# A change to a kernel

A Trainium2 kernel in raw Bass. Each change is traced through the code before it is run; then its result is given, and at the end why.

## The inputs

From the reference program:

~~~python
D_MODEL = 2048
BATCH = 1
SEQ = 512
DEPTH = 1
DEC_BATCH = 8
DEC_SEQ = 16
PAST_LEN = 256
CHUNK = 64
GLA_HEADS = 4
GLA_DK = D_MODEL // 2
GLA_DV = D_MODEL
GLA_DK_HEAD = GLA_DK // GLA_HEADS
GLA_DV_HEAD = GLA_DV // GLA_HEADS
GLA_GATE_RANK = 16
GLA_GATE_NORM = 16.0
CONV_CH = D_MODEL // 2
CONV_WIDTH = 31
PEER_HEADS = 8
PEER_NKEYS = 128
PEER_EXPERTS = PEER_NKEYS * PEER_NKEYS
PEER_DQ = 256
PEER_DQ_HALF = PEER_DQ // 2
PEER_TOPK = 16
PEER_BLOCK = 128
EPS = 1e-6
IN_WIDTHS = (GLA_DK, GLA_DK, GLA_DV, GLA_DV, GLA_GATE_RANK, 2 * CONV_CH, D_MODEL, D_MODEL)
D_IN = GLA_DK * 2 + GLA_DV * 2 + GLA_GATE_RANK + 2 * CONV_CH + 2 * D_MODEL
kernel_name = 'hybrid_gla_conformer_peer_stream_step'
_drawn_inputs = setup_inputs
def setup_inputs(seed: int = 0) -> dict:
    key = jax.random.key(seed)
    ks = jax.random.split(key, 32)
    D = D_MODEL
    L = DEPTH
    def nrm(k, shape, s):
        return jax.random.normal(k, shape, jnp.float32) * s
    return {
        'x_prompt': nrm(ks[0], (BATCH, SEQ, D), 1.0),
        'x_sample': nrm(ks[1], (DEC_BATCH, DEC_SEQ, D), 1.0),
        'state_gla': nrm(ks[2], (L, DEC_BATCH, GLA_HEADS, GLA_DK_HEAD, GLA_DV_HEAD), 0.1),
        'cache_conv': nrm(ks[3], (L, DEC_BATCH, CONV_WIDTH - 1, CONV_CH), 0.5),
        'c_prompt': nrm(ks[4], (BATCH, D), 1.0),
        'c_sample': nrm(ks[5], (DEC_BATCH, D), 1.0),
        'w_ada': nrm(ks[6], (L, D, 6 * D), 0.5 * D ** -0.5),
        'b_ada': nrm(ks[7], (L, 6 * D), 0.02),
        'g_pre_mix': 1.0 + nrm(ks[8], (L, D), 0.02),
        'g_post_mix': 1.0 + nrm(ks[9], (L, D), 0.02),
        'w_in': nrm(ks[10], (L, D, D_IN), D ** -0.5),
        'w_alpha_up': nrm(ks[11], (L, GLA_GATE_RANK, GLA_DK), GLA_GATE_RANK ** -0.5),
        'b_alpha': nrm(ks[12], (L, GLA_DK), 0.1),
        'g_gla_out': 1.0 + nrm(ks[13], (L, GLA_DV_HEAD), 0.02),
        'w_gla_o': nrm(ks[14], (L, GLA_DV, D), GLA_DV ** -0.5),
        'w_dw': nrm(ks[15], (L, CONV_WIDTH, CONV_CH), CONV_WIDTH ** -0.5),
        'b_dw': nrm(ks[16], (L, CONV_CH), 0.02),
        'g_conv_ln': 1.0 + nrm(ks[17], (L, CONV_CH), 0.02),
        'b_conv_ln': nrm(ks[18], (L, CONV_CH), 0.02),
        'w_conv_o': nrm(ks[19], (L, CONV_CH, D), CONV_CH ** -0.5),
        'w_out': nrm(ks[20], (L, D, D), D ** -0.5),
        'g_pre_ffn': 1.0 + nrm(ks[21], (L, D), 0.02),
        'g_post_ffn': 1.0 + nrm(ks[22], (L, D), 0.02),
        'w_pq': nrm(ks[23], (L, D, PEER_HEADS * PEER_DQ), D ** -0.5),
        'k_sub1': nrm(ks[24], (L, PEER_NKEYS, PEER_DQ_HALF), PEER_DQ_HALF ** -0.5),
        'k_sub2': nrm(ks[25], (L, PEER_NKEYS, PEER_DQ_HALF), PEER_DQ_HALF ** -0.5),
        'u_exp': nrm(ks[26], (L, PEER_EXPERTS, D), D ** -0.5),
        'v_exp': nrm(ks[27], (L, PEER_EXPERTS, D), 0.25),
    }
def setup_inputs(seed=0):
    import zlib
    import numpy as np
    out = dict(_drawn_inputs(seed))
    spreads = {}
    factors = {'g_gla_out': 2.719, 'b_conv_ln': 2.904, 'g_post_ffn': 8.0}
    for name, (base, spread) in spreads.items():
        noise = np.random.default_rng([zlib.crc32(name.encode()), seed]).standard_normal(out[name].shape)
        drawn = base * np.exp(spread * noise) if base else spread * noise
        out[name] = __import__('jax').numpy.asarray(drawn.astype(out[name].dtype))
    for name, factor in factors.items():
        out[name] = (out[name] * factor).astype(out[name].dtype)
    return out
~~~

## The kernel

This version passes the check below. Parts that the changes do not touch are left out, as marked.

~~~python
# ... lines 1 to 4 stand in the diff
from concourse import mybir
F32 = mybir.dt.float32
F32R = mybir.dt.float32r
U32 = mybir.dt.uint32
ALU = mybir.AluOpType
ACT = mybir.ActivationFunctionType
AX = mybir.AxisListType
P = 128
D = 2048
NP_TOK = 512
STREAMS = 8
ST_TOK = 16
NTOK = NP_TOK + STREAMS * ST_TOK
TT = NTOK // P
TP = NP_TOK // P
KD = D // P
# ... lines 21 to 32 left out
PH = 8
NKEY = 128
TOPK = 16
SLOTS = PH * TOPK
# ... lines 37 to 47 left out
K_ID, K_CUMP, K_RESTP, K_CUMS, K_RESTS, K_ONES, K_TRI, K_IOTA = (P * n for n in range(8))
# ... lines 49 to 51 left out
K_END = K_TOK + TT
ND = 3
DN = ND * P
GT = tuple(range(ND, TT))
UNIT = 1024
RAW = 6
# ... lines 58 to 77 left out
class Link:
    def __init__(self, eng, sem):
        self.eng, self.sem, self.base, self.n = eng, sem, 0, 0
    def mark(self, ins):
        ins.then_inc(self.sem, 1)
        self.n += 1
        return ins
    def sync(self, back=0):
        self.eng.wait_ge(self.sem, self.base + (self.n - back))
    def enter(self, i, per):
        self.outer, self.before = (self.base, self.n), self.base + self.n
# ... lines 89 to 97 left out
def _build(nc, a, stack):
    stage_sems = []
    def sem(name):
        stage_sems.append(nc.alloc_semaphore(name))
        return stage_sems[-1]
    @contextmanager
    def stage():
        before = len(stage_sems)
# ... lines 106 to 110 left out
    def dram(name, shape, dt=F32):
        return nc.dram_tensor(name, shape, dt).ap()
    def sb(st, name, shape, dt=F32):
        return st.enter_context(nc.sbuf_tensor(name, shape, dt))
# ... lines 115 to 121 left out
    d_x2, d_h2 = (dram(n, (NTOK, D)) for n in ("d_x2", "d_h2"))
    d_decay = dram("d_decay", (P, DK // P, 2 * TP + STREAMS))
    d_w = dram("d_w", (NKEY, P, DN))
    d_f3 = dram("d_f3", (P, D))
    d_post = d_mod[:, 5 * D:6 * D]
    kc_at = -(-nc.sbuf_base // 32) * 32
    kc = sb(stack, "kc", [P, K_END])
    area = -(-nc.sbuf_base // 32) * 32
    sb(stack, "act_area", [P, 2 * TT * KD * P])
    half = 4 * TT * KD * P
    act_hi = nc.alloc_sbuf_tensor_at("act_hi", [P, TT, KD, P], F32R, offset=area)
    act_lo = nc.alloc_sbuf_tensor_at("act_lo", [P, TT, KD, P], F32R, offset=area + half)
# ... lines 134 to 139 left out
    ps = stack.enter_context(nc.psum_tensor("ps", [P, 8, NCOL], F32))
# ... lines 141 to 166 left out
    def split_lo(dve, c, q):
        dve.wait_ge(w_hi_done, c * QPC + (q + 1))
        dve.tensor_tensor(w_lo[:, q % 2], w_in_st[:, q], w_hi[:, q % 2].bitcast(F32),
                          ALU.subtract).then_inc(w_split, 1)
# ... lines 171 to 224 left out
    with stage() as (st, block):
# ... lines 226 to 258 left out
        def _(pool):
            pool.dma_start(kc[:], a["consts"]).then_inc(s_const, 16)
            pool.dma_start(mod[:], a["b_ada"].broadcast_to([NSEQ, 6 * D])).then_inc(s_b, 16)
            for t in range(TT):
                pool.dma_start(x_rows[:, t], a["x"][t * P:(t + 1) * P, :]).then_inc(x_in[t], 16)
            pool.dma_start(g9[:], a["g_pre_mix"].broadcast_to([NSEQ, D])).then_inc(s_g9, 16)
            pool.wait_ge(s_const, 16)
            pool.wait_ge(gain_done, 1)
            pool.dma_start(g9[:], a["g_post_mix"].broadcast_to([NSEQ, D])).then_inc(s_g9, 16)
            pool.wait_ge(mt_taken, 1)
            pool.wait_ge(xt_taken, GROUPS)
            for k in range(KD):
# ... lines 271 to 274 left out
                pool.tensor_tensor(rows_k, rows_k, by_stream[0], ALU.add).then_inc(h_sample, 1)
            for n, name in ((1, "g_pre_ffn"), (2, "g_post_ffn")):
                pool.wait_ge(gain_done, n + 1)
                pool.dma_start(g9[:], a[name].broadcast_to([NSEQ, D])).then_inc(s_g9, 16)
# ... lines 279 to 284 left out
        def _(act):
            act.sem_inc(w_split, QPC)
# ... lines 287 to 306 left out
            def affine(c, j):
# ... lines 308 to 317 left out
                else:
                    act.wait_ge(h_prompt, k + 1)
                    act.wait_ge(h_sample, 2 * k + 2)
                    act.activation(act_hi[:, :, k], x_t[:, :, k], ACT.Copy).then_inc(h_hi, 1)
# ... lines 322 to 468 left out
    ex = sb(ln_scope, "ex", [P, 3, TT, NCOL])
# ... lines 470 to 472 left out
    at = np.cumsum([0, NTOK, HIST + NP_TOK, STREAMS * (HIST + ST_TOK), NP_TOK, NTOK - NP_TOK, TAPS + 1]).tolist()
# ... lines 474 to 939 left out
    with stage() as (st, block):
# ... lines 941 to 1045 left out
        def _(pe):
# ... lines 1047 to 1055 left out
            def weights(T):
                pe.wait_ge(tr_taken, T + 1)
                if T > 0:
                    pe.wait_ge(at_taken, T)
                for k in range(2):
                    mm = pe.matmul(ps[:, 1, 0:P], k_t[:, T % 2, k], q_st[:, T % 2, k] if T % TT < TP else diag_s(k),
                                   start=k == 0, stop=k == 1)
                if T % TT < TP:
                    for k in range(2):
                        mm = pe.matmul(ps[:, 1, P:P + CHUNK], k_t[:, T % 2, k], q_in1[:, T % 2, k],
                                       start=k == 0, stop=k == 1)
                mm.then_inc(at_ready, 1)
# ... lines 1068 to 1229 left out
    NH = 2 * PH
    top_at = 229344 - 4 * (2 * TT - 3) * NH * TOPK
    top_all = nc.alloc_sbuf_tensor_at("top_all", [P, TT, NH, TOPK], F32, offset=top_at)
    topi_a = nc.alloc_sbuf_tensor_at("topi_a", [P, 3, NH, TOPK], U32, offset=kc_at + 4 * K_CUMP)
    topi_b = nc.alloc_sbuf_tensor_at("topi_b", [P, TT - 3, NH, TOPK], U32, offset=top_at + 4 * TT * NH * TOPK)
    topi_all = [topi_a[:, t] if t < 3 else topi_b[:, t - 3] for t in range(TT)]
    def mid_stage(c_y, g_y, c_m, g_m, c_p, g_p):
# ... lines 1237 to 1240 left out
        with stage() as (st, block):
# ... lines 1242 to 1336 left out
            def _(pe):
# ... lines 1338 to 1394 left out
                def beside(i, q, t):
# ... lines 1396 to 1423 left out
            def _(act):
# ... lines 1425 to 1437 left out
                def high_blocks(q):
                    act.wait_ge(y_kept, TT * (q + 1))
                    act.activation(act_hi[:, :, QK * q:QK * (q + 1)], y_t[:, :, QK * q:QK * (q + 1)], ACT.Copy).then_inc(k_hi, 1)
# ... lines 1441 to 1496 left out
                def high(k):
                    act.wait_ge(h_prompt, k + 1)
                    act.wait_ge(h_sample, 2 * k + 2)
                    act.activation(act_hi[:, :, k], turned2[:, :, k], ACT.Copy).then_inc(h_hi, 1)
# ... lines 1501 to 1565 left out
            def _(dve):
                lk = link(dve, "dve")
                def low_blocks(q):
                    dve.wait_ge(k_hi, q + 1)
                    dve.tensor_tensor(act_lo[:, :, QK * q:QK * (q + 1)], y_t[:, :, QK * q:QK * (q + 1)],
                                      act_hi[:, :, QK * q:QK * (q + 1)].bitcast(F32), ALU.subtract).then_inc(k_lo, 1)
                split_lo(dve, c_y, 0)
                for i in range(n_ch):
# ... lines 1574 to 1585 left out
                    for t in range(TT):
# ... lines 1587 to 1589 left out
                        dve.tensor_tensor(y_ob[t], y_gt[:, t], y_ob[t], ALU.add).then_inc(y_rows, 1)
# ... lines 1591 to 1595 left out
                def add_x(t):
                    at = slice(t, t + 1)
                    dve.tensor_reduce(ns[:, 7, at], sqs[:, t], AX.X, ALU.add).then_inc(v1_sum, 1)
                    dve.wait_ge(v1_sum, t + 1)
                    dve.tensor_scalar(ns[:, 0, at], ns[:, 7, at], 1.0 / D, EPS, ALU.mult, ALU.add).then_inc(v1_var, 1)
                    dve.wait_ge(bank_free, (g_m + n_ch) * TT + t + 1)
                    dve.wait_ge(v1_std, t + 1)
                    dve.reciprocal(ns[:, 2, at], ns[:, 1, at]).then_inc(v1_rstd, 1)
                    dve.wait_ge(v1_rstd, t + 1)
                    dve.wait_ge(x_in[t % 3], 16 * (t // 3) + 16)
                    dve.scalar_tensor_tensor(out=x2[:, t], in0=x2[:, t], scalar=ns[:, 2, at], in1=x_bufs[t % 3],
                                             op0=ALU.mult, op1=ALU.add).then_inc(x2_done, 1)
                def scale_x2(t):
                    at = slice(t, t + 1)
                    dve.wait_ge(v2_sq, t + 1)
                    dve.tensor_scalar(ns[:, 4, at], ns[:, 3, at], 1.0 / D, EPS, ALU.mult, ALU.add).then_inc(v2_var, 1)
                    dve.wait_ge(v2_std, t + 1)
                    dve.reciprocal(ns[:, 6, at], ns[:, 5, at]).then_inc(v2_rstd, 1)
                    dve.wait_ge(v2_rstd, t + 1)
                    dve.tensor_scalar(rows2[:, t], x2[:, t], ns[:, 6, at], None, ALU.mult).then_inc(scaled, 1)
                for i in range(n_ch):
                    for q in range(1, QPC):
                        split_lo(dve, c_m + i, q)
                        if i == 0 and q == 1:
                            for t in range(TT):
# ... lines 1621 to 1623 left out
                                dve.tensor_tensor(act_lo[:, t, 3 * QK:4 * QK].rearrange("p k n -> p (k n)"),
                                                  ps[:, 5 + G % 2], at.bitcast(F32), ALU.subtract).then_inc(y_lo, 1)
# ... lines 1626 to 1639 left out
                def shift(k):
# ... lines 1641 to 1646 left out
                    dve.tensor_tensor(rows_k, rows_k, by_stream[0], ALU.add).then_inc(h_sample, 1)
                def low(k):
                    dve.wait_ge(h_hi, k + 1)
                    dve.tensor_tensor(act_lo[:, :, k], turned2[:, :, k], act_hi[:, :, k].bitcast(F32),
                                      ALU.subtract).then_inc(h_lo, 1)
# ... lines 1652 to 1657 left out
                def row_step(i, m):
# ... lines 1659 to 1666 left out
                    else:
                        dve.wait_ge(rows_used, 2 * i + 1)
                        dve.tensor_tensor(x2[:, t], x2[:, t], grow, ALU.add).then_inc(rows_used, 1)
                        dve.wait_ge(rows_used, 2 * i + 2)
                        dve.sem_inc(row_h, 1)
                def lists(n):
                    i, t = divmod(n, TT)
                    dve.wait_ge(p_copied, n + 1)
                    for r in range(2):
                        eight = slice(8 * r, 8 * r + 8)
# ... lines 1677 to 1690 left out
                    dve.sem_inc(p_free, 1)
                def settle():
                    lk.sync()
                    dve.sem_inc(p_gate, 1)
# ... lines 1695 to 1713 left out
                    lists((n_ch - 1) * TT + t)
    n_ch = D // NCOL
    mid_stage(c_o0, g_o0, c_o0 + n_ch, g_o0 + n_ch, c_o0 + 2 * n_ch, g_o0 + 2 * n_ch)
    main_scope.close()
    idx_all = sb(stack, "idx_all", [P, TT * SLOTS + TOPK], U32)
    wt_all = sb(stack, "wt_all", [P, TT * SLOTS])
# ... lines 1720 to 1729 stand in the diff
    NH = 2 * PH
    NW = P // 4
    NQ = P // 8
    NC = 88
    RING1, RING2 = 4, 5
    half = 4 * TT * KD * P
    spare = 4 * ND * KD * P
# ... lines 1737 to 1739 left out
        who = table[Q % len(table)]
        return who, sum(table[n % len(table)] == who for n in range(Q + 1))
    at_sb = nc.alloc_sbuf_tensor_at
    one1 = at_sb("one1", [P, RING1, 8, P], F32, offset=area + spare)
    hot = at_sb("hot", [P, PH, TOPK, TOPK], F32, offset=area + half + spare)
    dist = at_sb("dist", [P, 8, P], F32, offset=area + half + spare + 4 * NH * P)
# ... lines 1746 to 1751 stand in the diff
        pos = sb(st, "pos", [P, PH, TOPK], U32)
        step1 = sb(st, "step1", [P, PH, TOPK])
        row0 = sb(st, "row0", [P, TOPK])
        sel = sb(st, "sel", [P, TT, 2, PH, TOPK])
        idf = sb(st, "idf", [P, PH, TOPK])
        ex_t = sb(st, "ex_t", [P, 2, PH, TOPK])
# ... lines 1758 to 1770 stand in the diff
            t, q = divmod(Q, NQ)
            if who == "dve":
                made = eng.tensor_tensor(one1[:, Q % RING1], iota.unsqueeze(1).broadcast_to([P, 8, P]),
                                         id_t[:, t % 2, 0, 8 * q:8 * q + 8].unsqueeze(2).broadcast_to([P, 8, P]),
                                         ALU.is_equal)
            else:
                for j in range(8):
                    n = 8 * q + j
                    made = eng.tensor_scalar(one1[:, Q % RING1, j], iota, id_t[:, t % 2, 0, n:n + 1], None, ALU.is_equal)
            made.then_inc(s_one1[who], 1)
        def second_hot(eng, who, Q):
            if Q >= RING2:
                eng.wait_ge(w_ready, 2 * (Q - RING2) + 2)
            t, q = divmod(Q, NQ)
            for j in range(8):
                n = 8 * q + j
                made = eng.tensor_scalar(one2[:, Q % RING2, j], iota, id_t[:, t % 2, 1, n:n + 1],
                                         id_t[:, t % 2, 2, n:n + 1], ALU.is_equal, ALU.mult)
            made.then_inc(s_one2[who], 1)
        @block.sync
        def _(sp):
            for i in range(EARLY):
                sp.dma_start(u_early[:, i], a["u_turned"][i // 2, :, i % 2 * UNIT:(i % 2 + 1) * UNIT]).then_inc(u_landed[i], 16)
            for t in range(ND):
                for h in range(2):
# ... lines 1796 to 1803 stand in the diff
                pool.wait_ge(id_taken, t + 1)
                for q in range(NQ):
                    Q = t * NQ + q
                    if makers(SECOND_BY, Q)[0] == "pool":
                        second_hot(pool, "pool", Q)
                    if makers(FIRST_BY, Q)[0] == "pool":
                        first_hot(pool, "pool", Q)
        @block.tensor
        def _(pe):
            def turn_ids(t):
# ... lines 1814 to 1816 left out
                for n in range(3):
                    src = sel[:, t, n].rearrange("p h k -> p (h k)") if n < 2 else wt_all[:, t * SLOTS:(t + 1) * SLOTS]
                    mm = pe.transpose(ps[:, 5, n * P:(n + 1) * P], src, ident)
                mm.then_inc(id_ready, 1)
            def spread(t, q):
# ... lines 1822 to 1826 left out
                for h in range(2):
                    G = 2 * Q + h
                    if G >= 2:
                        pe.wait_ge(w_taken, G - 1)
# ... lines 1831 to 1833 left out
                    mm.then_inc(w_ready, 1)
# ... lines 1835 to 1839 left out
        def _(act):
            def weights(t):
                act.wait_ge(s_ex, t + 1)
                act.activation(ex_t[:, 1], ex_t[:, 0], ACT.Exp).then_inc(s_exd, 1)
            def near(t, q):
# ... lines 1845 to 1855 left out
                if Q >= RING1:
                    act.wait_ge(w_ready, 2 * (Q - RING1) + 2)
                act.activation(one1[:, Q % RING1], dist[:], ACT.Relu, scale=-1.0, bias=1.0).then_inc(s_one1["act"], 1)
            def take(t, g):
                G = t * NW + g
                act.wait_ge(w_ready, G + 1)
                h, n0 = 4 * g // (P // 2), 4 * g % (P // 2)
                if t > 0 and n0 == 0:
                    act.wait_ge(w_out[h], 16 * t)
                act.activation(w_buf[:, h, :, n0:n0 + 4], ps[:, 6 + G % 2].rearrange("p (n c) -> p c n", n=4),
                               ACT.Copy).then_inc(w_taken, 1)
            weights(0)
            for t in range(ND):
# ... lines 1869 to 1871 left out
                for q in range(NQ):
                    near(t, q)
                    if q > 0:
                        take(t, 2 * q - 2)
                        take(t, 2 * q - 1)
                    if q == 10:
# ... lines 1878 to 1884 stand in the diff
            lk.mark(dve.memset(idx_all[:, TT * SLOTS:], 0))
            equal = iter(())
            def extra(count=1):
                for Q in itertools.islice(equal, count):
                    t, q = divmod(Q, NQ)
                    if q == 0:
                        dve.wait_ge(id_taken, t + 1)
                    if makers(FIRST_BY, Q)[0] == "dve":
                        first_hot(dve, "dve", Q)
                    if makers(SECOND_BY, Q)[0] == "dve":
                        second_hot(dve, "dve", Q)
            def settle():
# ... lines 1897 to 1986 stand in the diff
    NG = len(GT)
    NS = NG * SLOTS
    LAG = 10
    LAGV = 4
    RUN = 4
    SWAPS = NKEY // RUN
    DEPTH = 4
    RING = 3
    NB = 8
    C_HI, C_LO, GWR = 5, 6, 3
    STEPS = NKEY + LAGV
    VSTEPS = 2 * NKEY
    N = 4 * NKEY
    BANKS = 2 * ND
    at_sb = nc.alloc_sbuf_tensor_at
    h_row = at_sb("h_row", [P, D], F32, offset=area + spare)
    acc = at_sb("acc", [P, D], F32, offset=area + spare + 4 * D)
    coefs = area + half + spare
    gob = at_sb("gob", [P, C_LO, DN], F32, offset=coefs)
    c_lo = at_sb("cx_lo", [P, C_LO, DN], F32R, offset=coefs)
    gwr = at_sb("gwr", [P, GWR, DN], F32, offset=coefs + 4 * C_LO * DN)
# ... lines 2008 to 2019 left out
    def u_item(n, j):
        return 2 * n + j + 2 * max(0, n - LAGV)
    def v_item(v):
        n = LAGV + v // 2
        return 2 * min(n + 1, NKEY) + 2 * (n - LAGV) + v % 2
# ... lines 2025 to 2030 left out
    events = []
    for s in range(NS):
        events.append(("dot", s))
        if s >= LAG:
            events.append(("add", s - LAG))
# ... lines 2036 to 2054 stand in the diff
        st_in = u_landed
        hi_done, lo_done, pe_used = sem("x_hidone"), sem("x_lodone"), sem("x_peused")
        gelu_done, gw_done = sem("x_gelu"), sem("x_gwdone")
        gwr_in = [sem(f"x_gwr{n}") for n in range(GWR)]
        chi_done, clo_done = sem("x_chi"), sem("x_clo")
        ev_done = sem("x_ev")
        h_in, f3_out, f3_in = [sem(f"x_h{g}") for g in range(NG)], sem("x_f3out"), sem("x_f3in")
        u_in = [sem(f"u_in{n}") for n in range(RING)]
        v_in = [sem(f"v_in{n}") for n in range(RING)]
# ... lines 2064 to 2066 left out
        s_sq, s_st, s_ms, s_sd, s_rs, s_f, y_done, s_y = (
            sem("x_" + n) for n in ("sq", "st", "ms", "sd", "rs", "f", "y", "out"))
        order = [TP, GT[0], *range(ND)]
        x_rows = [None] * TT
        for i, t in enumerate(order):
            x_rows[t] = x_more[:, i] if i < ND else u_ring[:, (NS - RING + i - ND) % RING]
        tile_done = sem("x_tiledone")
        @block.sync
        def _(sp):
            def load_item(i, src):
                if i < EARLY:
                    return
                if i >= RAW:
                    sp.wait_ge(pe_used, i - RAW + 1)
                sp.dma_start(stg[i % RAW], src).then_inc(st_in[i % RAW], 16)
# ... lines 2082 to 2096 stand in the diff
            for i, t in enumerate(order):
                if i >= ND:
                    sp.wait_ge(dotted, NS - RING + i - ND + 1)
                    sp.dma_start(x_rows[t], d_x2[t * P:(t + 1) * P, :]).then_inc(x_in[t], 16)
            for i, t in enumerate(order[:-1]):
                sp.wait_ge(y_done, i + 1)
                sp.dma_start(a["out_y"][t * P:(t + 1) * P, :], x_rows[t]).then_inc(s_y, 16)
            t = order[-1]
            for c in range(2):
                side = slice(c * UNIT, (c + 1) * UNIT)
                sp.wait_ge(y_done, TT + c)
                sp.dma_start(a["out_y"][t * P:(t + 1) * P, side], x_rows[t][:, side]).then_inc(s_y, 16)
            sp.wait_ge(s_y, 16 * (TT + 1))
        @block.gpsimd
        def _(pool):
            def fetch(ring, table, s, arrived):
                col = GT[s // SLOTS] * SLOTS + s % SLOTS
                pool.indirect_dma_start(
# ... lines 2115 to 2121 stand in the diff
                    pool.wait_ge(dotted, s + 1)
                    if s == SLOTS - 1:
                        pool.dma_start(h_row[:], d_h2[GT[1] * P:(GT[1] + 1) * P, :]).then_inc(h_in[1], 16)
                    fetch(u_ring, "u_exp", s + RING, u_in)
                if s < RING:
                    fetch(v_ring, "v_exp", s, v_in)
                if s >= LAG:
                    pool.wait_ge(added, s - LAG + 1)
                    if s - LAG == SLOTS - 1:
                        pool.dma_start(d_f3, acc[:]).then_inc(f3_out, 16)
                    fetch(v_ring, "v_exp", s - LAG + RING, v_in)
            for s in range(NS - LAG + RING, NS):
                pool.wait_ge(added, s - RING + 1)
                fetch(v_ring, "v_exp", s, v_in)
# ... lines 2136 to 2189 left out
        def _(act):
            def high(i):
                act.wait_ge(st_in[i % RAW], 16 * (i // RAW + 1))
                if i >= DEPTH:
                    act.wait_ge(pe_used, i - DEPTH + 1)
                act.activation(w_hi[:, i % DEPTH], stg[i % RAW], ACT.Copy).then_inc(hi_done, 1)
            def gelu(n):
                act.wait_ge(pe_used, u_item(n, 1) + 1)
                if n >= C_LO:
                    act.wait_ge(pe_used, last_use(n - C_LO) + 1)
                act.activation(gob[:, n % C_LO], ps[:, n % 2, 0:DN], ACT.Gelu).then_inc(gelu_done, 1)
            def coef_high(m):
                act.wait_ge(gw_done, m + 1)
                if m >= C_HI:
                    act.wait_ge(pe_used, last_use(m - C_HI) + 1)
                act.activation(c_hi[m % C_HI], gob[:, m % C_LO], ACT.Copy).then_inc(chi_done, 1)
# ... lines 2206 to 2209 left out
            def ask_last():
                act.wait_ge(pe_used, u_item(NKEY - 1, 1) + 1)
                act.wait_ge(f3_out, 16)
                act.dma_start(f3[:], d_f3).then_inc(f3_in, 16)
                act.dma_start(post[0][:], d_post[0:1].broadcast_to([P, D])).then_inc(p_in[0], 16)
                for j in range(STREAMS):
                    act.dma_start(post[1][j * ST_TOK:(j + 1) * ST_TOK],
                                  d_post[1 + j:2 + j].broadcast_to([ST_TOK, D])).then_inc(p_in[1], 16)
                for t in order[:ND]:
                    act.dma_start(x_rows[t], d_x2[t * P:(t + 1) * P, :]).then_inc(x_in[t], 16)
# ... lines 2220 to 2228 left out
            def whole(src, t):
                for c in range(2):
                    square(src[:, c * UNIT:(c + 1) * UNIT], ss[:, c, t:t + 1])
            def first_side(t):
                act.wait_ge(ev_done, SWAPS * BANKS + 2 * t + 2)
                square(f_sum[:, t, 0:UNIT], ss[:, 0, t:t + 1])
            for n in range(STEPS):
                if n < NKEY:
                    high(u_item(n, 0))
                if n > 0:
                    gelu_slots(n)
                if n < NKEY:
# ... lines 2241 to 2247 stand in the diff
                    high(v_item(2 * (n - LAGV) + 1))
                if n == NKEY:
                    ask_last()
                if n == NKEY + 1:
                    act.wait_ge(gw_done, NKEY)
                    act.wait_ge(added, NS)
                    whole(acc, TP)
                if n == NKEY + 2:
                    act.wait_ge(f3_in, 16)
                    whole(f3, GT[0])
            root(TP, 1)
            root(GT[0], 2)
            act.wait_ge(ev_done, SWAPS * BANKS)
            for t in range(ND):
# ... lines 2262 to 2269 left out
        def _(dve):
            def low(i):
                dve.wait_ge(hi_done, i + 1)
                dve.tensor_tensor(w_lo[i % RAW], stg[i % RAW], w_hi[:, i % DEPTH].bitcast(F32),
                                  ALU.subtract).then_inc(lo_done, 1)
            def weigh(n):
                dve.wait_ge(gelu_done, n + 1)
                dve.wait_ge(gwr_in[n % GWR], 16 * (n // GWR + 1))
                dve.tensor_tensor(gob[:, n % C_LO], gob[:, n % C_LO], gwr[:, n % GWR], ALU.mult).then_inc(gw_done, 1)
            def coef_low(m):
                dve.wait_ge(chi_done, m + 1)
                dve.tensor_tensor(c_lo[:, m % C_LO], gob[:, m % C_LO], c_hi[m % C_HI].bitcast(F32),
                                  ALU.subtract).then_inc(clo_done, 1)
            def dot_slot(s):
                dve.wait_ge(u_in[s % RING], 16 * (s // RING + 1))
                if s % SLOTS == 0:
                    dve.wait_ge(h_in[s // SLOTS], 16)
# ... lines 2287 to 2289 left out
            def add_slot(s):
# ... lines 2291 to 2297 left out
                dve.wait_ge(v_in[s % RING], 16 * (s // RING + 1))
                if s % SLOTS == 0:
                    if s > 0:
                        dve.wait_ge(f3_out, 16)
                    dve.tensor_scalar(acc[:], v_ring[:, s % RING], coef[:, s:s + 1], None, ALU.mult).then_inc(added, 1)
                else:
                    dve.wait_ge(added, s)
                    dve.scalar_tensor_tensor(out=acc[:], in0=v_ring[:, s % RING], scalar=coef[:, s:s + 1], in1=acc[:],
                                             op0=ALU.mult, op1=ALU.add).then_inc(added, 1)
# ... lines 2307 to 2311 left out
            def gathered(n, part):
                e0, e1 = events_before(n), events_before(n + 1)
                middle = (e0 + e1 + 1) // 2 if n < NKEY else e0
                for kind, s in events[(e0, middle)[part]:(middle, e1)[part]]:
                    play(kind, s)
            def put_by(s, tiles=range(ND)):
                side = s % 2 * UNIT
                if s < SWAPS:
                    dve.wait_ge(pe_used, v_item(s * 2 * RUN + RUN - 1) + 1)
                for t in tiles:
                    if s == SWAPS:
                        dve.wait_ge(tile_done, t + 1)
                    for hb in range(2):
                        kept = f_sum[:, t, side + hb * NCOL:side + (hb + 1) * NCOL]
                        bank = ps[:, 2 + 2 * t + hb]
                        if s < 2:
                            dve.tensor_copy(kept, bank).then_inc(ev_done, 1)
# ... lines 2329 to 2335 stand in the diff
                if n < NKEY:
# ... lines 2337 to 2342 stand in the diff
                    v = 2 * (n - LAGV)
                    low(v_item(v))
                    low(v_item(v + 1))
                    if v % (2 * RUN) == RUN:
                        put_by(v // (2 * RUN))
                    gathered(n, 1)
                elif n >= LAGV:
                    v = 2 * (n - LAGV)
                    if v % (2 * RUN) == RUN:
                        put_by(v // (2 * RUN))
                    low(v_item(v))
                    gathered(n, 1)
                    low(v_item(v + 1))
# ... lines 2356 to 2358 left out
            def mean_of(t, counted, n):
                dve.wait_ge(s_sq, counted)
                dve.tensor_tensor(ss[:, 2, t:t + 1], ss[:, 0, t:t + 1], ss[:, 1, t:t + 1], ALU.add).then_inc(s_st, 1)
                dve.wait_ge(s_st, n)
                dve.tensor_scalar(ss[:, 3, t:t + 1], ss[:, 2, t:t + 1], 1.0 / D, EPS,
                                  ALU.mult, ALU.add).then_inc(s_ms, 1)
            def inverse_of(t, n):
                dve.wait_ge(s_sd, n)
                dve.reciprocal(ss[:, 5, t:t + 1], ss[:, 4, t:t + 1]).then_inc(s_rs, 1)
# ... lines 2368 to 2370 left out
            def finish(t, f, n_rs, n_f, cols=slice(0, D)):
# ... lines 2372 to 2374 left out
                dve.scalar_tensor_tensor(out=x_rows[t][:, cols], in0=f[:, cols], scalar=ss[:, 5, t:t + 1],
                                         in1=x_rows[t][:, cols], op0=ALU.mult, op1=ALU.add).then_inc(y_done, 1)
# ... lines 2377 to 2442 left out
    for name, shape in OUTS.items():
# ... lines 2444 to 2453 left out
~~~

## The check

Each version is built for the chip and then run in the instruction-level simulator with its race detector on. The run must end, and the outputs must be finite and agree with the reference within bounds. A version can fail by a data race, a semaphore race, a deadlock, NaN or inf, wrong values, a read of memory that it has not written, or a refusal by the build. The simulator fills memory that was never written with NaN and refuses most reads of bytes that still belong to an earlier tile.

## Change 1, to the kernel above

~~~diff
--- before.py
+++ after.py
@@ -1,4 +1,5 @@
 import itertools
+from collections import namedtuple
 from contextlib import ExitStack, contextmanager
 import numpy as np
 import concourse.bass as bass
@@ -1720,10 +1721,92 @@
     lk = link(None, "dve")
     u_early = nc.alloc_sbuf_tensor_at("u_early", [P, EARLY, UNIT], F32, offset=top_at - 4 * EARLY * UNIT)
     u_landed = [sem(f"u_landed{n}") for n in range(RAW)]
-    route(nc, a, stage, sem, sb, kc, ps, (idx_all, wt_all, top_all, topi_all), area, d_w, lk, u_early, u_landed)
-    experts(nc, a, stage, sem, sb, ps, (idx_all, wt_all), act_hi, act_lo, kc_at, area, top_at, d_post, d_w, d_f3,
-            d_x2, d_h2, u_early, u_landed)
-def route(nc, a, stage, sem, sb, kc, ps, route_sb, area, d_w, lk, u_early, u_landed):
+    w_out = [sem(f"r_wout{h}") for h in range(2)]
+    route(nc, a, stage, sem, sb, kc, ps, (idx_all, wt_all, top_all, topi_all), area, d_w, lk, u_early, u_landed, w_out)
+    experts(nc, a, stage, sem, sb, ps, (idx_all, wt_all), act_hi, act_lo, kc, kc_at, area, top_at, d_post, d_w, d_f3,
+            d_x2, d_h2, u_early, u_landed, w_out, lk, top_all[:, TP], topi_all[TP])
+Lists = namedtuple("Lists", "topf cand best pos step1 row0 idf ex_t den hot pij pf")
+def step_rows(dve, lk, row0, kc):
+    lk.mark(dve.memset(row0[:, 0:1], 0.0))
+    lk.mark(dve.tensor_scalar(row0[:, 1:4], kc[:, K_IOTA + 1:K_IOTA + 4], 8.0, 8.0, ALU.mult, ALU.add))
+    lk.mark(dve.tensor_scalar(row0[:, 4:TOPK], kc[:, K_IOTA + 4:K_IOTA + TOPK], 4.0, 24.0, ALU.mult, ALU.add))
+def top16(dve, lk, settle, n, values, best, where):
+    for r in range(2):
+        eight = slice(8 * r, 8 * r + 8)
+        settle()
+        for j in range(n):
+            lk.mark(dve.max(best(j)[:, eight], values(j)))
+        settle()
+        for j in range(n):
+            lk.mark(dve.max_index(where(j)[:, eight], best(j)[:, eight], values(j)))
+        if r == 0:
+            settle()
+            for j in range(n):
+                lk.mark(dve.match_replace(values(j), best(j)[:, eight], values(j), -3.0e38))
+    lk.sync()
+def choose(dve, lk, t, top, topi, bufs, sel, kc, extra, settle, s_ex, s_exd, exps, idx_all, wt_all):
+    topf, cand, best, pos, step1, row0, idf, ex_t, den, hot, pij, pf = bufs
+    NC = 88
+    lk.mark(dve.tensor_copy(topf[:], topi))
+    pairs = top.rearrange("p (h two) k -> p h two k", two=2)
+    for i0, i1, width, at in ((0, 1, 16, 0), (1, 4, 8, 16), (4, TOPK, 4, 40)):
+        shape = [P, PH, i1 - i0, width]
+        lk.mark(dve.tensor_tensor(
+            cand[:, :, at:at + (i1 - i0) * width].rearrange("p h (i j) -> p h i j", j=width),
+            pairs[:, :, 0, i0:i1].unsqueeze(3).broadcast_to(shape),
+            pairs[:, :, 1, 0:width].unsqueeze(2).broadcast_to(shape), ALU.add))
+    extra()
+    lk.sync()
+    top16(dve, lk, settle, PH, lambda h: cand[:, h], lambda h: best[:, h], lambda h: pos[:, h])
+    lk.mark(dve.tensor_tensor(ex_t[:, 0], best[:], best[:, :, 0:1].broadcast_to([P, PH, TOPK]),
+                              ALU.subtract))
+    lk.sync()
+    dve.sem_inc(s_ex, 1)
+    for n, bits in enumerate((3, 4, 8)):
+        lk.mark(dve.tensor_scalar(pij[:, n], pos[:], bits, None, ALU.bitwise_and))
+    lk.mark(dve.tensor_copy(pij[:, 3], pos[:]))
+    keyf = topf[:].rearrange("p (h two) k -> p h two k", two=2)
+    lk.mark(dve.tensor_copy(step1[:, :, 0], keyf[:, :, 0, 0]))
+    lk.mark(dve.tensor_tensor(step1[:, :, 1:], keyf[:, :, 0, 1:], keyf[:, :, 0, 0:TOPK - 1], ALU.subtract))
+    extra()
+    lk.sync()
+    lk.mark(dve.tensor_copy(pf[:], pij[:]))
+    lk.sync()
+    wide = [P, PH, TOPK, TOPK]
+    lk.mark(dve.tensor_tensor(hot[:], pf[:, 3].unsqueeze(3).broadcast_to(wide),
+                              row0[:].unsqueeze(1).unsqueeze(1).broadcast_to(wide), ALU.is_ge))
+    for n, end in ((1, 40.0), (2, 16.0)):
+        lk.mark(dve.scalar_tensor_tensor(out=pf[:, n], in0=pf[:, 3], scalar=end, in1=pf[:, n],
+                                         op0=ALU.is_lt, op1=ALU.mult))
+    lk.sync()
+    lk.mark(dve.tensor_tensor(hot[:], hot[:], step1[:].unsqueeze(2).broadcast_to(wide), ALU.mult))
+    lk.mark(dve.tensor_tensor(pf[:, 0], pf[:, 0], pf[:, 1], ALU.add))
+    lk.sync()
+    lk.mark(dve.tensor_tensor(pf[:, 0], pf[:, 0], pf[:, 2], ALU.add))
+    lk.mark(dve.tensor_reduce(sel[:, 0], hot[:], AX.X, ALU.add))
+    extra()
+    lk.sync()
+    number = kc[:, K_IOTA:K_IOTA + TOPK].unsqueeze(1).unsqueeze(1).broadcast_to(wide)
+    lk.mark(dve.tensor_tensor(hot[:], pf[:, 0].unsqueeze(3).broadcast_to(wide), number, ALU.is_equal))
+    lk.sync()
+    lk.mark(dve.tensor_tensor(hot[:], hot[:], keyf[:, :, 1].unsqueeze(2).broadcast_to(wide), ALU.mult))
+    extra()
+    lk.sync()
+    lk.mark(dve.tensor_reduce(sel[:, 1], hot[:], AX.X, ALU.add))
+    lk.sync()
+    if t >= ND:
+        lk.mark(dve.scalar_tensor_tensor(out=idf[:], in0=sel[:, 1], scalar=float(NKEY), in1=sel[:, 0],
+                                         op0=ALU.mult, op1=ALU.add))
+        lk.sync()
+        lk.mark(dve.tensor_copy(idx_all[:, t * SLOTS:(t + 1) * SLOTS], idf[:].rearrange("p h k -> p (h k)")))
+    dve.wait_ge(s_exd, exps)
+    lk.mark(dve.tensor_reduce(den[:, 0], ex_t[:, 1], AX.X, ALU.add))
+    lk.sync()
+    lk.mark(dve.reciprocal(den[:, 1], den[:, 0]))
+    lk.sync()
+    lk.mark(dve.tensor_tensor(wt_all[:, t * SLOTS:(t + 1) * SLOTS].rearrange("p (h k) -> p h k", h=PH),
+                              ex_t[:, 1], den[:, 1].unsqueeze(2).broadcast_to([P, PH, TOPK]), ALU.mult))
+def route(nc, a, stage, sem, sb, kc, ps, route_sb, area, d_w, lk, u_early, u_landed, w_out):
     idx_all, wt_all, top_all, topi_all = route_sb
     ident = kc[:, K_ID:K_ID + P]
     iota = kc[:, K_IOTA:K_IOTA + P]
@@ -1746,6 +1829,7 @@
     pij = at_sb("pij", [P, 4, PH, TOPK], U32, offset=area + half + spare + 4 * NH * P + 32 * P)
     pf = at_sb("pf", [P, 4, PH, TOPK], F32, offset=area + half + spare + 4 * NH * P + 48 * P)
     with stage() as (st, block):
+        w_buf = sb(st, "w_buf", [P, 2, NKEY, P // 2])
         topf = sb(st, "topf", [P, NH, TOPK])
         cand = sb(st, "cand", [P, PH, NC])
         best = sb(st, "best", [P, PH, TOPK])
@@ -1758,13 +1842,13 @@
         den = sb(st, "den", [P, 2, PH])
         id_t = sb(st, "id_t", [P, 2, 3, P])
         one2 = sb(st, "one2", [P, RING2, 8, P])
-        w_buf = sb(st, "w_buf", [P, 2, NKEY, P // 2])
+        bufs = Lists(topf, cand, best, pos, step1, row0, idf, ex_t, den, hot, pij, pf)
         assert nc.sbuf_base <= 229344 - 4 * (2 * TT - 3) * NH * TOPK - 4 * EARLY * UNIT
         s_ex, s_exd, gate, route_done = sem("r_ex"), sem("r_exd"), sem("r_gate"), sem("r_done")
         id_ready, id_taken, s_dist = (sem("r_" + n) for n in ("idready", "idtaken", "dist"))
         s_one1 = {who: sem("r_one1" + who) for who in ("act", "pool", "dve")}
         s_one2 = {who: sem("r_one2" + who) for who in ("pool", "dve")}
-        w_ready, w_taken, w_out = sem("r_wready"), sem("r_wtaken"), [sem(f"r_wout{h}") for h in range(2)]
+        w_ready, w_taken, w_out = sem("r_wready"), sem("r_wtaken"), w_out
         def first_hot(eng, who, Q):
             if Q >= RING1:
                 eng.wait_ge(w_ready, 2 * (Q - RING1) + 2)
@@ -1796,8 +1880,6 @@
                     sp.wait_ge(w_taken, t * NW + (h + 1) * NW // 2)
                     sp.dma_start(d_w[:, :, t * P + h * P // 2:t * P + (h + 1) * P // 2].rearrange("c p n -> p c n"),
                                  w_buf[:, h]).then_inc(w_out[h], 16)
-            for h in range(2):
-                sp.wait_ge(w_out[h], 16 * ND)
         @block.gpsimd
         def _(pool):
             for t in range(ND):
@@ -1878,7 +1960,6 @@
                         weights(t + 1)
                 take(t, NW - 2)
                 take(t, NW - 1)
-            weights(TT - 1)
         @block.vector
         def _(dve):
             lk.eng = dve
@@ -1897,90 +1978,16 @@
                 extra(2)
                 lk.sync()
                 dve.sem_inc(gate, 1)
-            def top16(n, values, best, where):
-                for r in range(2):
-                    eight = slice(8 * r, 8 * r + 8)
-                    settle()
-                    for j in range(n):
-                        lk.mark(dve.max(best(j)[:, eight], values(j)))
-                    settle()
-                    for j in range(n):
-                        lk.mark(dve.max_index(where(j)[:, eight], best(j)[:, eight], values(j)))
-                    if r == 0:
-                        settle()
-                        for j in range(n):
-                            lk.mark(dve.match_replace(values(j), best(j)[:, eight], values(j), -3.0e38))
-                lk.sync()
-            lk.mark(dve.memset(row0[:, 0:1], 0.0))
-            lk.mark(dve.tensor_scalar(row0[:, 1:4], kc[:, K_IOTA + 1:K_IOTA + 4], 8.0, 8.0, ALU.mult, ALU.add))
-            lk.mark(dve.tensor_scalar(row0[:, 4:TOPK], kc[:, K_IOTA + 4:K_IOTA + TOPK], 4.0, 24.0, ALU.mult, ALU.add))
-            for t in range(TT):
+            step_rows(dve, lk, row0, kc)
+            for t in range(ND + 1):
                 equal = iter(range((t - 1) * NQ, t * NQ) if 0 < t <= ND else ())
-                top = top_all[:, t]
-                lk.mark(dve.tensor_copy(topf[:], topi_all[t]))
-                pairs = top.rearrange("p (h two) k -> p h two k", two=2)
-                for i0, i1, width, at in ((0, 1, 16, 0), (1, 4, 8, 16), (4, TOPK, 4, 40)):
-                    shape = [P, PH, i1 - i0, width]
-                    lk.mark(dve.tensor_tensor(
-                        cand[:, :, at:at + (i1 - i0) * width].rearrange("p h (i j) -> p h i j", j=width),
-                        pairs[:, :, 0, i0:i1].unsqueeze(3).broadcast_to(shape),
-                        pairs[:, :, 1, 0:width].unsqueeze(2).broadcast_to(shape), ALU.add))
-                extra()
-                lk.sync()
-                top16(PH, lambda h: cand[:, h], lambda h: best[:, h], lambda h: pos[:, h])
-                lk.mark(dve.tensor_tensor(ex_t[:, 0], best[:], best[:, :, 0:1].broadcast_to([P, PH, TOPK]),
-                                          ALU.subtract))
-                lk.sync()
-                dve.sem_inc(s_ex, 1)
-                for n, bits in enumerate((3, 4, 8)):
-                    lk.mark(dve.tensor_scalar(pij[:, n], pos[:], bits, None, ALU.bitwise_and))
-                lk.mark(dve.tensor_copy(pij[:, 3], pos[:]))
-                keyf = topf[:].rearrange("p (h two) k -> p h two k", two=2)
-                lk.mark(dve.tensor_copy(step1[:, :, 0], keyf[:, :, 0, 0]))
-                lk.mark(dve.tensor_tensor(step1[:, :, 1:], keyf[:, :, 0, 1:], keyf[:, :, 0, 0:TOPK - 1], ALU.subtract))
-                extra()
-                lk.sync()
-                lk.mark(dve.tensor_copy(pf[:], pij[:]))
-                lk.sync()
-                wide = [P, PH, TOPK, TOPK]
-                lk.mark(dve.tensor_tensor(hot[:], pf[:, 3].unsqueeze(3).broadcast_to(wide),
-                                          row0[:].unsqueeze(1).unsqueeze(1).broadcast_to(wide), ALU.is_ge))
-                for n, end in ((1, 40.0), (2, 16.0)):
-                    lk.mark(dve.scalar_tensor_tensor(out=pf[:, n], in0=pf[:, 3], scalar=end, in1=pf[:, n],
-                                                     op0=ALU.is_lt, op1=ALU.mult))
-                lk.sync()
-                lk.mark(dve.tensor_tensor(hot[:], hot[:], step1[:].unsqueeze(2).broadcast_to(wide), ALU.mult))
-                lk.mark(dve.tensor_tensor(pf[:, 0], pf[:, 0], pf[:, 1], ALU.add))
-                lk.sync()
-                lk.mark(dve.tensor_tensor(pf[:, 0], pf[:, 0], pf[:, 2], ALU.add))
-                lk.mark(dve.tensor_reduce(sel[:, t, 0], hot[:], AX.X, ALU.add))
-                extra()
-                lk.sync()
-                number = kc[:, K_IOTA:K_IOTA + TOPK].unsqueeze(1).unsqueeze(1).broadcast_to(wide)
-                lk.mark(dve.tensor_tensor(hot[:], pf[:, 0].unsqueeze(3).broadcast_to(wide), number, ALU.is_equal))
-                lk.sync()
-                lk.mark(dve.tensor_tensor(hot[:], hot[:], keyf[:, :, 1].unsqueeze(2).broadcast_to(wide), ALU.mult))
-                extra()
-                lk.sync()
-                lk.mark(dve.tensor_reduce(sel[:, t, 1], hot[:], AX.X, ALU.add))
-                lk.sync()
-                if t >= ND:
-                    lk.mark(dve.scalar_tensor_tensor(out=idf[:], in0=sel[:, t, 1], scalar=float(NKEY), in1=sel[:, t, 0],
-                                                     op0=ALU.mult, op1=ALU.add))
-                    lk.sync()
-                    lk.mark(dve.tensor_copy(idx_all[:, t * SLOTS:(t + 1) * SLOTS], idf[:].rearrange("p h k -> p (h k)")))
-                dve.wait_ge(s_exd, t + 1)
-                lk.mark(dve.tensor_reduce(den[:, 0], ex_t[:, 1], AX.X, ALU.add))
-                lk.sync()
-                lk.mark(dve.reciprocal(den[:, 1], den[:, 0]))
-                lk.sync()
-                lk.mark(dve.tensor_tensor(wt_all[:, t * SLOTS:(t + 1) * SLOTS].rearrange("p (h k) -> p h k", h=PH),
-                                          ex_t[:, 1], den[:, 1].unsqueeze(2).broadcast_to([P, PH, TOPK]), ALU.mult))
+                choose(dve, lk, t, top_all[:, t], topi_all[t], bufs, sel[:, t], kc, extra, settle, s_ex, s_exd, t + 1,
+                       idx_all, wt_all)
                 lk.sync()
                 dve.sem_inc(route_done, 1)
                 extra(NQ)
-def experts(nc, a, stage, sem, sb, ps, route_sb, act_hi, act_lo, kc_at, area, top_at, d_post, d_w, d_f3,
-            d_x2, d_h2, u_early, u_landed):
+def experts(nc, a, stage, sem, sb, ps, route_sb, act_hi, act_lo, kc, kc_at, area, top_at, d_post, d_w, d_f3,
+            d_x2, d_h2, u_early, u_landed, w_out, lk, top, topi):
     idx_all, wt_all = route_sb
     half = 4 * TT * KD * P
     spare = 4 * ND * KD * P
@@ -2036,19 +2043,40 @@
     events += [("add", s) for s in range(NS - LAG, NS)]
     def events_before(n):
         steady = max(0, min(n, NKEY) - LAGV)
-        return min(2 * max(0, min(n, LAGV) - 2) + 4 * steady + (steady + 2) // 8 + 2 * max(0, n - NKEY), len(events))
+        return min(4 * steady + (steady + 3) // 6 + 2 * max(0, n - NKEY), len(events))
     def dots_before(n):
         return sum(kind == "dot" for kind, s in events[:events_before(n)])
+    base_at = nc.sbuf_base
     with stage() as (st, block):
+        f_sum = sb(st, "f_sum", [P, ND, D])
+        v_ring = sb(st, "v_ring", [P, RING, D])
+        u_ring = sb(st, "u_ring", [P, RING, D])
+        lists_at = -(-nc.sbuf_base // 32) * 32 - 4 * D
+        assert lists_at >= 4 * NKEY * P + base_at
         w_hi = sb(st, "x_hi", [P, DEPTH, UNIT], F32R)
-        u_ring = sb(st, "u_ring", [P, RING, D])
-        v_ring = sb(st, "v_ring", [P, RING, D])
-        f_sum = sb(st, "f_sum", [P, ND, D])
         raw_at = -(-nc.sbuf_base // 32) * 32
         raw = sb(st, "x_stage", [P, RAW - EARLY - 1, UNIT])
         lo = at_sb("x_lo", [P, RAW - EARLY - 1, UNIT], F32R, offset=raw_at)
         c_more = sb(st, "cx_hi", [P, C_HI - 3, DN], F32R)
+        idf = sb(st, "x_idf", [P, PH, TOPK])
+        row0 = sb(st, "x_row0", [P, TOPK])
+        den = sb(st, "x_den", [P, 2, PH])
         assert nc.sbuf_base <= top_at - 4 * EARLY * UNIT
+        NC = 88
+        cand_at, best_at = lists_at, lists_at + 4 * PH * NC
+        step_at = best_at + 8 * SLOTS
+        cand = at_sb("x_cand", [P, PH, NC], F32, offset=cand_at)
+        pij = at_sb("x_pij", [P, 4, PH, TOPK], U32, offset=cand_at)
+        best = at_sb("x_best", [P, PH, TOPK], F32, offset=best_at)
+        pos = at_sb("x_pos", [P, PH, TOPK], U32, offset=best_at + 4 * SLOTS)
+        sel = at_sb("x_sel", [P, 2, PH, TOPK], F32, offset=best_at)
+        step1 = at_sb("x_step1", [P, PH, TOPK], F32, offset=step_at)
+        topf = at_sb("x_topf", [P, 2 * PH, TOPK], F32, offset=step_at + 4 * SLOTS)
+        pf = at_sb("x_pf", [P, 4, PH, TOPK], F32, offset=step_at + 12 * SLOTS)
+        hot = at_sb("x_hot", [P, PH, TOPK, TOPK], F32, offset=area + spare + 4 * D)
+        ex_t = at_sb("x_ex", [P, 2, PH, TOPK], F32, offset=coefs + 4 * (C_LO + GWR + 1) * DN)
+        bufs = Lists(topf, cand, best, pos, step1, row0, idf, ex_t, den, hot, pij, pf)
+        s_ex, s_exd, gate, chosen = (sem("x_" + n) for n in ("ex", "exd", "gate", "chosen"))
         stg = [u_early[:, n] for n in range(EARLY)] + [raw[:, n] for n in range(RAW - EARLY - 1)] + [raw_one[:]]
         w_lo = [lo_early[:, n] for n in range(EARLY)] + [lo[:, n] for n in range(RAW - EARLY - 1)] + [lo_one[:]]
         c_hi = [c_more[:, n] for n in range(C_HI - 3)] + [c_top[:, n] for n in range(2)] + [c_one[:]]
@@ -2082,15 +2110,23 @@
             def load_v(v):
                 c, col = key_of(v), half_of(v) * UNIT
                 load_item(v_item(v), a["v_exp"][c * P:(c + 1) * P, col:col + UNIT])
-            for n in range(STEPS):
+            def load_weights(n):
+                if n >= GWR:
+                    sp.wait_ge(gw_done, n - GWR + 1)
+                sp.dma_start(gwr[:, n % GWR], d_w[n]).then_inc(gwr_in[n % GWR], 16)
+            for n in range(RAW // 2):
+                for j in range(2):
+                    load_item(u_item(n, j), a["u_turned"][n, :, j * UNIT:(j + 1) * UNIT])
+            sp.dma_start(h_row[:], d_h2[GT[0] * P:(GT[0] + 1) * P, :]).then_inc(h_in[0], 16)
+            for h in range(2):
+                sp.wait_ge(w_out[h], 16 * ND)
+            for n in range(RAW // 2):
+                load_weights(n)
+            for n in range(RAW // 2, STEPS):
                 if n < NKEY:
                     for j in range(2):
                         load_item(u_item(n, j), a["u_turned"][n, :, j * UNIT:(j + 1) * UNIT])
-                    if n >= GWR:
-                        sp.wait_ge(gw_done, n - GWR + 1)
-                    sp.dma_start(gwr[:, n % GWR], d_w[n]).then_inc(gwr_in[n % GWR], 16)
-                    if n == 2:
-                        sp.dma_start(h_row[:], d_h2[GT[0] * P:(GT[0] + 1) * P, :]).then_inc(h_in[0], 16)
+                    load_weights(n)
                 if n >= LAGV:
                     for v in (2 * (n - LAGV), 2 * (n - LAGV) + 1):
                         load_v(v)
@@ -2115,7 +2151,11 @@
                     out=ring[:, s % RING], out_offset=None, in_=a[table],
                     in_offset=bass.IndirectOffsetOnAxis(ap=idx_all[:, col:col + 1], axis=0)
                 ).then_inc(arrived[s % RING], 16)
+            for h in range(2):
+                pool.wait_ge(w_out[h], 16 * ND)
             for s in range(RING):
+                if s == RING - 1:
+                    pool.wait_ge(chosen, 1)
                 fetch(u_ring, "u_exp", s, u_in)
             for s in range(NS):
                 if s + RING < NS:
@@ -2241,7 +2281,13 @@
                     high(u_item(n, 1))
                 if 1 <= n < NKEY + 1:
                     gelu(n - 1)
-                if 2 <= n < NKEY + 2:
+                if n == LAGV - 1:
+                    act.wait_ge(s_ex, 1)
+                    act.activation(ex_t[:, 1], ex_t[:, 0], ACT.Exp).then_inc(s_exd, 1)
+                if n == LAGV:
+                    for m in range(LAGV - 2):
+                        coef_high(m)
+                if LAGV <= n < NKEY + 2:
                     coef_high(n - 2)
                 if n >= LAGV:
                     high(v_item(2 * (n - LAGV)))
@@ -2329,7 +2375,29 @@
                         else:
                             dve.wait_ge(ev_done, (s - 2) * BANKS + 2 * t + hb + 1)
                             dve.tensor_tensor(kept, bank, kept, ALU.add).then_inc(ev_done, 1)
-            for n in range(STEPS):
+            def first_lows():
+                for n in range(LAGV):
+                    for j in range(2):
+                        low(u_item(n, j))
+                        if n > 0:
+                            yield n
+            lk.eng = dve
+            beside = first_lows()
+            def extra():
+                next(beside, None)
+            def settle():
+                extra()
+                lk.sync()
+                dve.sem_inc(gate, 1)
+            step_rows(dve, lk, row0, kc)
+            choose(dve, lk, TP, top, topi, bufs, sel, kc, extra, settle, s_ex, s_exd, 1, idx_all, wt_all)
+            lk.sync()
+            dve.sem_inc(chosen, 1)
+            for n in beside:
+                pass
+            for n in range(LAGV - 1):
+                weigh(n)
+            for n in range(LAGV, STEPS):
                 if n < NKEY:
                     low(u_item(n, 0))
                 gathered(n, 0)
@@ -2337,6 +2405,9 @@
                     low(u_item(n, 1))
                 if 1 <= n < NKEY + 1:
                     weigh(n - 1)
+                if n == LAGV:
+                    for m in range(LAGV - 2):
+                        coef_low(m)
                 if 2 <= n < NKEY + 2:
                     coef_low(n - 2)
                 if n >= NKEY:
~~~

### Trace

1. Hunks in order.
- Import of `namedtuple`.
- `w_out` is allocated beside `u_landed` and passed to both stages. `Lists`, `step_rows`, `top16` and `choose` become module functions.
- Route: `w_buf` becomes the first stage buffer. SP's final waits on `w_out`, ACT's `weights(TT - 1)` and tile 4 are dropped.
- Experts: new arguments, new `events_before`, stage buffers reordered, list buffers laid over `u_ring` slot 2, over `acc` and behind the coefficients, and four new semaphores.
- Experts SP: loads for n=0..2 first, then `h_row`, the `w_out` waits, then `d_w`.
- Pool: waits on `w_out`, and on `chosen` before slot 2.
- ACT: the exp at n=3, with `coef_high(0)` and `coef_high(1)` moved to n=4.
- DVE: a prologue with `choose` for tile 4, `low` of items 0..7 and `weigh` 0..2, then a loop from n=4 with `coef_low(0)` and `coef_low(1)` added there.

2. Route's counts. TT=5, ND=3, TP=4, GT=(3,4). `for t in range(ND + 1)` runs tiles 0..3. `equal` covers the Q of tiles 0, 1 and 2 at t=1, 2, 3. ACT calls `weights(0)` and then `weights(t + 1)` for t=0..2, so `s_exd` reaches 4. The last wait is `t + 1` = 4. The counts match.

3. Are the `w_buf` stores still in flight when experts writes over it? `w_buf` takes 2·128·64·4 = 65536 bytes from the stage base. Experts puts there `f_sum` (24576), `v_ring` (24576) and `u_ring` slots 0 and 1 (16384), 65536 in all; `assert lists_at >= 4 * NKEY * P + base_at` holds the list buffers beyond it. Pool waits for both `w_out[h]` at 48 before any fetch. `f_sum` is first written in `put_by`, after `v_item(3)`. Those products need coefficients from `weigh`, hence from `gwr_in`, and SP issues `load_weights` only after both `w_out` waits. 48 is the full count of three DMAs per semaphore, so every store has landed. The same waits order the `d_w` reads. Closed.

4. Lifetime of `w_out`. It is allocated outside either stage, as `u_landed` is, and nothing increments it after route's third store. ACT's `16 * t` waits are unchanged. No printed clear touches it.

5. List buffers in `u_ring` slot 2, 8192 bytes: `cand` 0..2816, `best` and `pos` 2816..3840, `step1` ..4352, `topf` ..5376, `pf` ..7424. That fits. Aliases inside:
- `pij` (2048) is over `cand`, whose last reader is the second `max_index`. `top16` ends in `lk.sync()` before `pij` is written.
- `sel[:, 0]` is over `best`. `best` is last read in the subtract into `ex_t`, which is synced.
- `sel[:, 1]` is over `pos`, whose last reads fill `pij`; several syncs lie between.
The fetch of slot 2 follows `pool.wait_ge(chosen, 1)`, incremented after the final `lk.sync()`. No overlap in time.

6. `hot` is 8·16·16·4 = 8192 bytes, exactly `acc`. `acc` is first written by the first `add_slot`, in DVE's loop after the synced `choose`. `h_row` ends where `hot` starts. `ex_t` begins at coefs+15360 and ends at +16384, the end of the two tiles of room. `gob` and `gwr` end at 13824. What lies between 13824 and 15360 is not printed, but `ex_t` starts after one more DN row.

7. Deadlock through exp? ACT reaches the exp at n=3 after high(6), high(7) and gelu(2). high(7) needs `pe_used` 4 and gelu(2) needs 6, so DVE must have done low(5) before it waits on `s_exd`. The generator's first `next` does low(0), low(1), low(2), and each later one does a single low: six calls reach low(7). `choose` makes one `extra()` and five `settle()` calls before `dve.sem_inc(s_ex, 1)`, exactly six. low(7) needs high(7), which stands before ACT's exp wait. Items 6 and 7 are loaded at SP's n=3 after `pe_used` 1 and 2, before `load_weights(3)`, which waits for `gw_done` 1. No cycle.

8. SP after that: `gw_done` 1 comes from weigh(0), after the prologue, needing gelu(0) and `gwr_in[0]`. Neither depends on item 8. At n=4 ACT does high(8), high(9), gelu(3), coef_high(0), (1), (2), needing `gw_done` 3, given by the prologue. DVE does low(8), low(9), weigh(3), coef_low(0), (1), (2), needing `chi_done` 3. weigh(3) needs gelu(3), which comes before ACT's coef_high, and `gwr` row 0 reloaded after `gw_done` 1. Then high and low of v items 10 and 11 follow in the same order on both engines. It advances.

9. Event counts. `events_before(4)` = 0 + 3//6 = 0, `events_before(5)` = 4, `events_before(6)` = 8, `events_before(7)` = 12. No DVE event is skipped by starting at n=4. Middle: n=66 gives 248 + 65//6 = 258. At n=127: 492 + 21 = 513, capped to the 512 events. Step 6 plays dots 8, 9, 10 and add 0. By step 6 `dots_before(6)` = 8, so slot 0's dot is old enough for ACT. The bodies of `gelu_slots` and `add_slot` are partly left out. Pool's slot 2 fetch waits only on `chosen`, which needs no fetch.

10. Writers of the moved reads. `top_all[:, 4]` sits at top_at+4096..5120 and `topi_b[:, 1]` at top_at+6144..7168. `kc[:, K_IOTA:...]` begins at byte 3584 of `kc`; `topi_a` covers only bytes 512..3584, so iota survives to the end of route. In experts the placements of `raw_one`, `lo_one` and `c_top` are left out, and both `kc_at` and `top_at` are passed for such reuse. Item 5 is loaded into `raw_one` with no wait on `chosen`. If those 4096 bytes covered iota or the tile 4 lists, DMA and DVE would race. A placement at top_at would avoid both. The deciding lines are left out. `c_top` is safe in time: its first write is coef_high(2) at n=4, after `gw_done` 3 and therefore after `choose`.

11. `lk` continues on its own semaphore, with `lk.eng = dve` set again. Every dependent DVE pair in `choose` has a sync between. That matters, since the Trainium skill (VectorE: DVE Perf Modes) says the drain does not make a same-engine read after write safe. The intervening lows use separate buffers. `wt_all` and `idx_all` of tile 4 are complete before `chosen`, and later DVE readers follow that sync.

12. Space in experts grows by 512+64+64 = 640 bytes, checked by the unchanged assert. `EARLY`, `K_TOK` and some buffers are left out, so the total cannot be formed.

13. Weighing. The printed waits close the ring reuse, the exp chain and the counts. The riskiest new access is the fetch into `u_ring` over live stores and lists, closed by `pool.wait_ge(w_out[h], 16 * ND)` and `pool.wait_ge(chosen, 1)`. The remaining doubt is `raw_one` against iota or the tile 4 lists, which would be a data race. On the printed lines the forecast is a pass.

Verdict before the run: it passes the check (chance of passing: 69 in 100).

### Result

The version passed the check. It also gave the right result on a Trainium2 chip.

## Why change 1 passed

A near version deadlocked:

~~~text
DeadlockException: Deadlock detected!
simulate(): machine quiescent with 42 timeline(s) still parked — deadlock:
  core 0 I-16499: parked on SemWait { wait: SyncWait { sync_type: semaphore, id: 130, ant_name: Some("x_gwdone"), wait_mode: sem_ge_imm, wait_value: Some(1), wait_reg: None }, receive_overhead_ns: 0 }
  core 0 I-17785: parked on SemWait { wait: SyncWait { sync_type: semaphore, id: 125, ant_name: Some("x_chosen"), wait_mode: sem_ge_imm, wait_value: Some(1), wait_reg: None }, receive_overhead_ns: 8 }
[cut]
~~~

From that version to this one:

~~~diff
--- before.py
+++ after.py
@@ -2278,11 +2278,11 @@
                 if n > 0:
                     gelu_slots(n)
-                if n == LAGV - 1:
-                    act.wait_ge(s_ex, 1)
-                    act.activation(ex_t[:, 1], ex_t[:, 0], ACT.Exp).then_inc(s_exd, 1)
                 if n < NKEY:
                     high(u_item(n, 1))
                 if 1 <= n < NKEY + 1:
                     gelu(n - 1)
+                if n == LAGV - 1:
+                    act.wait_ge(s_ex, 1)
+                    act.activation(ex_t[:, 1], ex_t[:, 0], ACT.Exp).then_inc(s_exd, 1)
                 if n == LAGV:
                     for m in range(LAGV - 2):
~~~

The easiest place to break is the exp handshake in ACT's step n=3. DVE interleaves `low` with `choose`. The first `extra()` runs items 0, 1 and 2, and each later call runs one more. One `extra()` and five `settle()` calls precede `dve.sem_inc(s_ex, 1)`, so `low` of item 7 also stands before it, and that `low` waits for `hi_done` 8.

ACT now issues `high(u_item(n, 1))`, which is item 7, and only then `act.wait_ge(s_ex, 1)`. `high` of item 7 needs `pe_used` 4 and the following gelu needs 6. Items up to 5 can reach that without the exp, so no cycle exists.

The near version put the `s_ex` wait before that `high`. DVE then waited for the eighth `hi_done`, while ACT waited for DVE's `s_ex`. The message shows the consequences: a timeline parked on `x_gwdone` at 1, likely SP in `load_weights(3)` because no `weigh` ran, and one on `x_chosen` at 1, likely Pool before slot 2. The ACT and DVE pair itself is not in the printed part. The rule comes from the code: an engine's queue is in order, so a producer must stand before any wait whose release depends on it.

The trace in hindsight. The forecast was right. Step 7 decided it: six calls reach `low(7)`, and `high(7)` stands before the exp wait. Step 9 is false twice. "`events_before(7)` = 12" should be 13, since 4·3 + 6//6 = 13. "Step 6 plays dots 8, 9, 10 and add 0" leaves out dot 11, the fifth event. The other numbers recount as given. Step 10's doubt about `raw_one` over iota or the tile 4 lists rested on left-out placements; the clean race detector run settles it for the simulator, and the chip run gave the right result. Steps 6 and 9 also noted left-out lines, and step 12 left the space total to the assert, which held.

To carry over. When one engine's serial work is interleaved with steps that consume another engine's output, count the steps played before each handshake, and check that the other engine issues every output they need ahead of its own wait on that handshake.
